# A change to a kernel

A Trainium2 kernel in raw Bass. Each change is traced through the code before it is run; then its result is given, and at the end why.

## The inputs

From the reference program:

~~~python
D_MODEL = 1024
BATCH = 1
SEQ = 256
DEPTH = 2
CHUNK = 64
Q_BLOCK = 128
N_MEM = 256
H_A = 4
DQK_A = 64
DV_A = 2 * DQK_A
H_B = 4
DH_B = 64
LEFT_CHUNKS = 8
REL_MAX = 128
H_C = 4
DH_C = 64
H_IDX = 8
D_IDX = 64
TOPK_MAX = 256
D_MIX = H_A * DV_A + H_B * DH_B + H_C * DH_C
SPLITS = (H_A * 2 * DQK_A, H_A * 2 * DQK_A, H_A * DV_A,
          H_B * DH_B, H_B * DH_B, H_B * DH_B,
          H_C * DH_C, H_C * DH_C, H_C * DH_C,
          H_IDX * D_IDX, D_IDX, H_IDX)
N_IN = sum(SPLITS)
H_X = 4
DH_X = D_MODEL // H_X
D_FF = 2816
N_EXPERTS = 8
TOP_K = 2
D_FF_E = 3584
ALPHA = (2.0 * DEPTH) ** 0.25
BETA = (8.0 * DEPTH) ** -0.25
LN_EPS = 1e-5
RMS_EPS = 1e-6
NEG_INF = -1e30
kernel_name = "hybrid_chunk_causal_diff_band_dsa_moe_encoder"
_drawn_inputs = setup_inputs
def setup_inputs(seed: int = 0) -> dict:
    key = jax.random.key(seed)
    ks = jax.random.split(key, 27)
    def nrm(k, shape, scale):
        return jax.random.normal(k, shape, jnp.float32) * scale
    n_dense = (DEPTH + 1) // 2
    n_moe = DEPTH // 2
    return {
        'x': nrm(ks[0], (BATCH, SEQ, D_MODEL), 1.0),
        'mem': nrm(ks[1], (BATCH, N_MEM, D_MODEL), 1.0),
        'w_in': nrm(ks[2], (DEPTH, D_MODEL, N_IN), D_MODEL ** -0.5),
        'lam_q1': nrm(ks[3], (DEPTH, DQK_A), 0.1),
        'lam_k1': nrm(ks[4], (DEPTH, DQK_A), 0.1),
        'lam_q2': nrm(ks[5], (DEPTH, DQK_A), 0.1),
        'lam_k2': nrm(ks[6], (DEPTH, DQK_A), 0.1),
        'diff_norm_g': 1.0 + nrm(ks[7], (DEPTH, DV_A), 0.02),
        'rel_bias': nrm(ks[8], (DEPTH, H_B, 2 * REL_MAX + 1), 0.1),
        'w_out': nrm(ks[9], (DEPTH, D_MIX, D_MODEL), D_MIX ** -0.5 * BETA),
        'ln1_g': 1.0 + nrm(ks[10], (DEPTH, D_MODEL), 0.02),
        'ln1_b': nrm(ks[11], (DEPTH, D_MODEL), 0.02),
        'xattn_wq': nrm(ks[12], (DEPTH, D_MODEL, D_MODEL), D_MODEL ** -0.5),
        'xattn_wk': nrm(ks[13], (DEPTH, D_MODEL, D_MODEL), D_MODEL ** -0.5),
        'xattn_wv': nrm(ks[14], (DEPTH, D_MODEL, D_MODEL), D_MODEL ** -0.5),
        'xattn_wo': nrm(ks[15], (DEPTH, D_MODEL, D_MODEL), D_MODEL ** -0.5 * BETA),
        'ln2_g': 1.0 + nrm(ks[16], (DEPTH, D_MODEL), 0.02),
        'ln2_b': nrm(ks[17], (DEPTH, D_MODEL), 0.02),
        'ffn_w1': nrm(ks[18], (n_dense, D_MODEL, D_FF), D_MODEL ** -0.5),
        'ffn_w3': nrm(ks[19], (n_dense, D_MODEL, D_FF), D_MODEL ** -0.5),
        'ffn_w2': nrm(ks[20], (n_dense, D_FF, D_MODEL), D_FF ** -0.5 * BETA),
        'moe_router': nrm(ks[21], (n_moe, D_MODEL, N_EXPERTS), D_MODEL ** -0.5),
        'moe_w1': nrm(ks[22], (n_moe, N_EXPERTS, D_MODEL, D_FF_E), D_MODEL ** -0.5),
        'moe_w3': nrm(ks[23], (n_moe, N_EXPERTS, D_MODEL, D_FF_E), D_MODEL ** -0.5),
        'moe_w2': nrm(ks[24], (n_moe, N_EXPERTS, D_FF_E, D_MODEL), D_FF_E ** -0.5 * BETA),
        'ln3_g': 1.0 + nrm(ks[25], (DEPTH, D_MODEL), 0.02),
        'ln3_b': nrm(ks[26], (DEPTH, D_MODEL), 0.02),
    }
def setup_inputs(seed=0):
    import zlib
    import numpy as np
    out = dict(_drawn_inputs(seed))
    spreads = {}
    factors = {'diff_norm_g': 5.533, 'rel_bias': 7.602}
    for name, (base, spread) in spreads.items():
        noise = np.random.default_rng([zlib.crc32(name.encode()), seed]).standard_normal(out[name].shape)
        drawn = base * np.exp(spread * noise) if base else spread * noise
        out[name] = __import__('jax').numpy.asarray(drawn.astype(out[name].dtype))
    for name, factor in factors.items():
        out[name] = (out[name] * factor).astype(out[name].dtype)
    return out
~~~

## The kernel

This version passes the check below. Parts that the changes do not touch are left out, as marked.

~~~python
import math
from contextlib import ExitStack
import numpy as np
import concourse.bass as bass
from concourse import mybir
P = 128
F32 = mybir.dt.float32
F32R = mybir.dt.float32r
BF16 = mybir.dt.bfloat16
I32 = mybir.dt.int32
ALU = mybir.AluOpType
ACT = mybir.ActivationFunctionType
AX = mybir.AxisListType.X
CHUNK = 64
H_A, DQK_A = 4, 64
DV_A = 2 * DQK_A
H_B, DH_B = 4, 64
H_C, DH_C = 4, 64
# ... lines 19 to 41 left out
PLAN = [
# ... lines 43 to 47 left out
    ("scores", "A0"), ("max", "A0"), ("scores", "A1"), ("max", "A1"), ("exp", "A0"),
    ("tile", "QB", "a"), ("select", 1, 1), ("exp", "A1"),
# ... lines 50 to 52 left out
    ("scores", "B0"), ("scores", "C0"), ("max", "B0"), ("max", "C0"), ("exp", "B0"), ("exp", "C0"),
# ... lines 54 to 84 left out
def through(group):
    return GROUPS.index("C0" if group == "B0" else group) + 1
def hybrid_encoder(nc, x, mem, w_in, lam_q1, lam_k1, lam_q2, lam_k2, diff_norm_g, rel_bias, w_out,
                   ln1_g, ln1_b, xattn_wq, xattn_wk, xattn_wv, xattn_wo, ln2_g, ln2_b,
                   ffn_w1, ffn_w3, ffn_w2, moe_router, moe_w1, moe_w3, moe_w2, ln3_g, ln3_b, out):
    _, SEQ, D = x.shape
# ... lines 91 to 105 left out
    slopes = [2.0 ** (-8.0 * i / (H_A + H_C)) for i in range(1, H_A + H_C + 1)]
# ... lines 107 to 110 left out
    M_QA, M_KA, M_QB, M_KB, M_QC, M_KC, M_QI, M_KI = 0, 4, 8, 10, 12, 14, 12, 16
    M_ALL = 17
# ... lines 113 to 121 left out
    with ExitStack() as ctx:
# ... lines 123 to 126 left out
        PS = ctx.enter_context(nc.psum_tensor("PS", [P, 8, 512], F32))
        floats = {}
        arena_at = 0
        for name, n in (("RAW", SLOTS * PIECE), ("SPH", SLOTS * PIECE), ("SPL", SLOTS * PIECE),
                        ("QK", M_ALL * SEQ), ("VN", TB * D), ("KX", KT * N_MEM), ("VX", TB * D),
                        ("XTH", KT * SEQ), ("XTL", KT * SEQ), ("YMH", KT * N_MEM), ("YML", KT * N_MEM),
                        ("E", 3072), ("PT", 3072), ("H", TB * D)):
            floats[name] = arena_at
            arena_at += n
        sb("arena", [P, arena_at])
        arena_base = nc.sbuf_base - 4 * arena_at
        def over(name, shape, dt=F32, region=None, at=0):
            return nc.alloc_sbuf_tensor_at(name, shape, dt, offset=arena_base + 4 * (floats[region or name] + at))
        RAW = over("RAW", [P, SLOTS * PIECE])
        SPH = over("SPH", [P, SLOTS * PIECE], F32R)
        SPL = over("SPL", [P, SLOTS * PIECE], F32R)
        QK = over("QK", [P, M_ALL, SEQ])
        H = over("H", [P, TB, D])
        N = sb("N", [P, TB, D])
        VN = over("VN", [P, TB, D])
        KX = over("KX", [P, KT, N_MEM])
        VX = over("VX", [P, TB, D])
        XTH = over("XTH", [P, KT, SEQ], F32R)
        XTL = over("XTL", [P, KT, SEQ], F32R)
        YMH = over("YMH", [P, KT, N_MEM], F32R)
        YML = over("YML", [P, KT, N_MEM], F32R)
        E = over("E", [P, 3072])
        PT = over("PT", [P, 3072])
        WI = sb("WI", [P, TB, H_IDX])
        GB = sb("GB", [P, 2, D])
        HK = sb("HK", [P, 2, H_B, P])
        iden = sb("iden", [P, P])
        flip8 = sb("flip8", [P, P])
        idenb = sb("idenb", [P, P], BF16)
        slopeI = sb("slopeI", [P, H_A + H_C, P], BF16)
        dist = sb("dist", [P, 2 * P], BF16)
        maskB = sb("maskB", [P, P], BF16)
        maskI = sb("maskI", [P, 2 * P])
        selb = sb("selb", [P, 3 * P], BF16)
        LG = sb("LG", [P, 6, KT])
        LB = sb("LB", [P, 6, KT])
        gain = sb("gain", [P, DEPTH])
        neglam = sb("neglam", [P, DEPTH])
        lam_work = sb("lam_work", [P, 4 * DEPTH])
        st = sb("st", [P, TB, 2, 6])
        mv = sb("mv", [P, TB, 2])
        var = sb("var", [P, TB])
        rstd = sb("rstd", [P, TB])
        mhalf = sb("mhalf", [P, 4])
        top8 = sb("top8", [P, 8])
        mx = sb("mx", [P, 8, 8])
        nmx = sb("nmx", [P, 8, 8])
        sums = sb("sums", [P, 8, 8])
        rs = sb("rs", [P, 8, 8])
        mix = sb("mix", [P, 4])
        ss = sb("ss", [P, 4])
        rms = sb("rms", [P, 4])
        wi_turned = PT[:, 0:SEQ]
        isc = PT[:, 2048:2048 + 2 * P]
        work = PT[:, 2304:2304 + 2 * P]
        sq = PT[:, 2560:3072].rearrange("p (h d) -> p h d", h=4)
        stage = over("stage", [P, KT * N_MEM], F32, "KX")
        stage_lam, stage_iota, stage_gain, stage_sq = (stage[:, 0:512], stage[:, 512:768], stage[:, 768:768 + DV_A],
                                                       stage[:, 1024:1280])
        rows_g, rows_b = PT[0:6 * KT, 0:P], PT[0:6 * KT, P:2 * P]
        TURN = [PT[:, 1024 + 512 * k:1536 + 512 * k] for k in range(4)]
        EV = {
            "A0": E[:, 0:1024].rearrange("p (h k) -> p h k", k=P),
            "A1": E[:, 1024:3072].rearrange("p (h k) -> p h k", k=2 * P),
            "B0": E[:, 0:512].rearrange("p (h k) -> p h k", k=P),
            "C0": E[:, 512:1024].rearrange("p (h k) -> p h k", k=P),
            "B1": E[:, 1024:2048].rearrange("p (h k) -> p h k", k=2 * P),
            "C1": E[:, 2048:3072].rearrange("p (h k) -> p h k", k=2 * P),
            "X0": E[:, 0:1024].rearrange("p (h k) -> p h k", k=2 * P),
            "X1": E[:, 1024:2048].rearrange("p (h k) -> p h k", k=2 * P),
        }
        DOT = {1: E[:, 1024:3072].rearrange("p (h k) -> p h k", k=2 * P),
               0: E[:, 0:1024].rearrange("p (h k) -> p h k", k=P)}
        def heads(ap):
            return ap.rearrange("p (h k) -> p h k", k=P)
        PTV = {"TB0": heads(PT[:, 0:512]), "TC0": heads(PT[:, 512:1024]),
               "TA0": heads(PT[:, 1024:1536]), "TA1": heads(PT[:, 1536:2048]), "TA2": heads(PT[:, 2048:2560]),
               "TB1": heads(PT[:, 1024:1536]), "TB2": heads(PT[:, 1536:2048]),
# ... lines 210 to 222 stand in the diff
        def maps_of(group):
            return 8 if group[0] == "A" else 4
        def place(h, n):
            return (h % 2) * (n // 2) + h // 2
        DOTS = {1: PS[:, 0:4, :].rearrange("p b (m k) -> p (b m) k", k=2 * P),
                0: PS[:, 4:6, :].rearrange("p b (m k) -> p (b m) k", k=P)}
        def tile_bank(name):
            return PS[:, 6 + TILE_AT[name] % 2, :]
        R1 = {"a": VN, "b": KX}
        R3 = {"a": VX, "b": over("R3b", [P, PIECE], F32, "QK", 0)}
        R2 = {"a": over("R2a", [P, PIECE], F32, "QK", PIECE), "b": over("R2b", [P, PIECE], F32, "RAW", 0)}
        flat = {"R1a": over("R1a_flat", [P, PIECE], F32, "VN"), "R1b": over("R1b_flat", [P, PIECE], F32, "KX"),
                "R3a": over("R3a_flat", [P, PIECE], F32, "VX"), "R3b": R3["b"]}
        first_free, second_free, third_free = [slice(g % SLOTS * PIECE, (g % SLOTS + 1) * PIECE)
                                               for g in (ALL - 3, ALL - 2, ALL - 1)]
        S1H = {"a": SPH[:, first_free], "b": SPH[:, third_free]}
        S1L = {"a": SPL[:, first_free], "b": SPL[:, third_free]}
        S3H = {"a": SPH[:, second_free], "b": over("S3bh", [P, PIECE], F32R, "E")[:]}
        S3L = {"a": SPL[:, second_free], "b": over("S3bl", [P, PIECE], F32R, "PT", 1024)[:]}
        S2H = {"a": over("S2ah", [P, PIECE], F32R, "H")[:], "b": over("S2bh", [P, PIECE], F32R, "E", PIECE)[:]}
        S2L = {"a": over("S2al", [P, PIECE], F32R, "QK", PIECE)[:], "b": over("S2bl", [P, PIECE], F32R, "RAW", 0)[:]}
        HRH = over("HRH", [P, TB, D], F32R, "YMH")
        HRL = over("HRL", [P, TB, D], F32R, "YML")
        XGH = over("XGH", [P, KT, P], F32R, "XTH")
        XGL = over("XGL", [P, KT, P], F32R, "XTL")
        ONE = over("ONE", [P, TB, P], F32R, "RAW", PIECE)
        TURNED = over("TURNED", [P, 4, FE], F32R, "RAW", PIECE + TB * P)
        HTH = {"a": TURNED[:, 0, :], "b": TURNED[:, 1, :]}
        HTL = {"a": TURNED[:, 2, :], "b": TURNED[:, 3, :]}
        after_turned = PIECE + TB * P + 4 * FE
        small = over("small", [P, 4 * FE + 4 * P + D], F32, "RAW", after_turned)
        SIL = {"a": small[:, 0:FE], "b": small[:, FE:2 * FE]}
        HID = {"a": small[:, 2 * FE:3 * FE], "b": small[:, 3 * FE:4 * FE]}
        GATED = small[:, 1024:1280].rearrange("p (b s) -> p b s", b=TB)
        GATEDT = small[:, 1280:1536]
        YE = small[:, 1536:2560]
        tables_at = after_turned + 4 * FE + 4 * P + D
        FSIL = E[:, 0:512]
        FHID = E[:, 512:1024]
        FHH = over("FHH", [P, 2, SEQ], F32R, "E", 1024)
        FHL = over("FHL", [P, 2, SEQ], F32R, "E", 1536)
        iota_s = sb("iota_s", [P, 2 * P])
        before = sb("before", [P, P])
        ones = sb("ones", [P, P])
        router = sb("router", [P, KT, N_EXPERTS])
        logit = over("logit", [P, TB, 16], F32, "RAW", tables_at)
        best = over("best", [P, TB, 8], F32, "RAW", tables_at + 32)
        take1 = over("take1", [P, TB, 8], F32, "RAW", tables_at + 48)
        take2 = over("take2", [P, TB, 8], F32, "RAW", tables_at + 64)
        left1 = over("left1", [P, TB, 16], F32, "RAW", tables_at + 80)
        left2 = over("left2", [P, TB, 16], F32, "RAW", tables_at + 112)
        chosen = sb("chosen", [P, TB, N_EXPERTS])
        gate = sb("gate", [P, TB, N_EXPERTS])
        gtmp = sb("gtmp", [P, TB, N_EXPERTS])
        gw = sb("gw", [P, TB, 4])
        rank = sb("rank", [P, TB, N_EXPERTS])
        cand = sb("cand", [1, N_EXPERTS])
        ctmp = sb("ctmp", [1, N_EXPERTS])
        full = sb("full", [1, 4])
        fulli = sb("fulli", [1, 4], I32)
        s_x = sem("s_x")
        s_mem = sem("s_mem")
        s_rows = sem("s_rows")
        s_lam = sem("s_lam")
        s_table = sem("s_table")
        s_table_out = sem("s_table_out")
        s_router = sem("s_router")
        s_keys = sem("s_keys")
        s_out = sem("s_out")
        out_ready = sem("out_ready")
        pool_done = sem("pool_done")
        iden_ready = sem("iden_ready")
        rows_blank = sem("rows_blank")
        columns_ready = sem("columns_ready")
        columns_done = sem("columns_done")
        mem_ready = sem("mem_ready")
        mem_done = sem("mem_done")
        tail_done = sem("tail_done")
        dist_done = sem("dist_done")
        lam_ready = sem("lam_ready")
# ... lines 303 to 370 left out
        scratch = nc.dram_tensor("rel_tail", [DEPTH * H_B, 2 * P], F32, kind="Internal")
# ... lines 372 to 418 left out
        def _(sp):
# ... lines 420 to 449 left out
            def feed_forward():
# ... lines 451 to 458 left out
                piece(g % SLOTS, ffn_w1, slice(0, 2 * P), g - 2)
                piece((g + 1) % SLOTS, ffn_w3, slice(0, 2 * P), g - 1)
# ... lines 461 to 466 left out
                piece(g % SLOTS, ffn_w2, slice(D_FF - 2 * P, D_FF), g - 2)
# ... lines 468 to 504 left out
        def _(pool):
            o = Order(pool, order_pool)
            g = nc.gpsimd
            table = PT[0:DEPTH * H_B, 2 * P:2 * P + R]
            tail = PT[0:DEPTH * H_B, 768:768 + 2 * P]
# ... lines 510 to 519 left out
            o.link(g.memset(flip8[:], 0.0))
            o.link(g.affine_select(out=flip8[:], in_=flip8[:], compare_op=ALU.not_equal, fill=1.0 / SCALE,
                                   base=1 - P, pattern=[[1, P]], channel_multiplier=1))
            o.link(g.memset(idenb[:], 0.0))
            o.link(g.affine_select(out=idenb[:], in_=idenb[:], compare_op=ALU.not_equal, fill=1.0, base=0,
                                   pattern=[[-1, P]], channel_multiplier=1))
            o.link(g.memset(slopeI[:], 0.0))
            for j, s in enumerate(slopes):
                o.link(g.affine_select(out=slopeI[:, j, :], in_=slopeI[:, j, :], compare_op=ALU.not_equal,
# ... lines 529 to 535 left out
            o.link(g.memset(maskB[:], 0.0))
            o.link(g.memset(maskB[0:CHUNK, CHUNK:P], -FAR))
# ... lines 538 to 550 left out
            for layer in range(DEPTH):
                exp_done.wait(pool, layer, 0)
                near = bass.AP(rel_bias.tensor, 1, [[H_B * R, DEPTH], [1, P], [R, H_B], [1, P]])
                far = bass.AP(scratch, 0, [[H_B * 2 * P, DEPTH], [1, P], [2 * P, H_B], [1, P]])
                pool.dma_start(HK[:, 0], near[layer]).then_inc(hankel_loaded.sem, 16)
                pool.dma_start(HK[:, 1], far[layer]).then_inc(hankel_loaded.sem, 16)
                tile_taken["v"].wait(pool, layer, TAKEN["v"].index("KI") + 1)
                pool.dma_start(QK[D_IDX:2 * D_IDX, M_KI, :], QK[0:D_IDX, M_KI, :]).then_inc(s_keys, 16)
# ... lines 559 to 568 left out
        def _(pe):
            mm = pe.matmul
            def turn(dst, src, n=P):
                return pe.transpose(dst, src, iden[0:n, 0:n])
            def mm3(dst, wh, wl, xh, xl, start, stop):
                mm(dst, wh, xh, start=start, stop=False)
                mm(dst, wh, xl, start=False, stop=False)
                return mm(dst, wl, xh, start=False, stop=stop)
# ... lines 577 to 620 left out
            def rows_times(dst, weights, kind, layer):
                for b in range(TB):
                    for t in range(KT):
# ... lines 624 to 627 left out
                        last = mm(dst[:, b * 8:b * 8 + 8], TURN[k][:, c:c + P], weights(t),
# ... lines 629 to 639 left out
                taken("KI", layer)
                bank = begin("WI", layer)
                for b in range(TB):
                    last = pe.transpose(bank[:, b * 8:b * 8 + 8], wi_turned[D_IDX:SMALL, b * P:(b + 1) * P],
                                        iden[D_IDX:SMALL, D_IDX:SMALL])
                ready(last)
            def project_turned(name, g, XH, XL, layer):
                bank = begin(name, layer)
                WH, WL = [by_tiles(w) for w in parts(g)]
                for m in range(2):
                    c = slice(m * P, (m + 1) * P)
                    for t in range(KT):
                        if name == "QX0" and m == 0:
                            fresh(4, t, layer)
                        last = mm3(bank[:, m * SEQ:(m + 1) * SEQ], WH[:, t, c], WL[:, t, c], XH[:, t, :], XL[:, t, :],
                                   t == 0, t == KT - 1)
                ready(last)
            def rows_product(dsts, g, XH, XL, await_act=None):
                WH, WL = [by_tiles(w) for w in parts(g)]
                for b in range(TB):
                    r = slice(b * P, (b + 1) * P)
                    for t in range(KT):
                        if await_act:
                            await_act(b, t)
                        last = mm3(dsts[b], XH[:, t, r], XL[:, t, r], WH[:, t, :], WL[:, t, :], t == 0, t == KT - 1)
                    yield last
            def project_rows(name, g, XH, XL, layer):
                bank = begin(name, layer)
                for last in rows_product([bank[:, 0:256], bank[:, 256:512]], g, XH, XL):
                    pass
                ready(last)
            def accumulate(name, layer):
                j = int(name[2])
                if name == "WX0":
                    exp_done.wait(pe, layer, 8)
                def await_outputs(b, t):
                    if name == "WO0" and t % 4 == 0:
                        taken(f"Y{'AB'[t // 4]}{b}", layer)
                    elif name == "WX0" and b == 0 and t % 2 == 0:
                        taken(f"OX{t // 2}", layer)
                c = slice((j % 2) * 256, (j % 2) * 256 + 256)
                dsts = [PS[:, 2 * (j // 2) + b, c] for b in range(TB)]
                for last in rows_product(dsts, FIRST[layer] + PIECE_AT[name], XTH, XTL, await_outputs):
                    last.then_inc(acc_ready.sem, 1)
            def group_free(group, layer):
                if group == "A0":
                    relu_done.wait(pe, layer, 2)
                elif group == "A1":
                    relu_done.wait(pe, layer, 1)
                elif group in ("B0", "C0"):
                    exp_done.wait(pe, layer, 1)
                elif group in ("B1", "C1"):
                    exp_done.wait(pe, layer, 2)
                elif group == "X0":
                    exp_done.wait(pe, layer, 4)
                else:
                    sum_done.wait(pe, layer, 4)
            def made(ins):
                ins.then_inc(scores_ready.sem, 1)
            def index_dots(b, layer):
                if b == 1:
                    for name in ("QI0", "QI1"):
                        taken(name, layer)
                    pe.wait_ge(s_keys, 16 * (layer + 1))
                    sum_done.wait(pe, layer, 0)
                    if layer == 0:
                        pe.wait_ge(columns_done, 3)
                        pe.wait_ge(mem_done, 1)
                for h in range(H_IDX):
                    r = slice(64 * (h % 2), 64 * (h % 2) + 64)
                    last = mm(DOTS[b][:, place(h, H_IDX), :], QK[r, M_QI + h // 2, b * P:(b + 1) * P],
                              QK[r, M_KI, 0:NKEYS[b]], start=True, stop=True)
                last.then_inc(dots_ready.sem, 1)
            def scores_a(b, layer):
                group = f"A{b}"
                if b == 0:
                    if layer == 0:
                        pe.wait_ge(pool_done, 1)
                        pe.wait_ge(dist_done, 1)
                    taken("KA0", layer)
# ... lines 720 to 732 stand in the diff
                if b == 0:
                    hankel_loaded.wait(pe, layer, 1)
                    taken("KB", layer)
                group_free(group, layer)
# ... lines 737 to 748 stand in the diff
                group_free(group, layer)
                selected.wait(pe, layer, b + 1)
                if b == 0:
                    taken("KC", layer)
                n = NKEYS[b]
# ... lines 754 to 764 stand in the diff
                    taken("KX3", layer)
                group_free(f"X{b}", layer)
                for h in range(H_X):
                    if b == 0:
                        taken(f"QX{h}", layer)
                    for c in range(2):
                        last = mm(score(f"X{b}", h), QK[:, 2 * h + c, b * P:(b + 1) * P], KX[:, 2 * h + c, :],
                                  start=(c == 0), stop=(c == 1))
                made(last)
            def turn_probs(name, group, k, layer):
                if group[0] == "A":
                    probs_ready.wait(pe, layer, 1 + int(group[1]))
                elif group[0] == "X":
                    probs_ready.wait(pe, layer, 3 + int(group[1]))
                else:
                    exp_done.wait(pe, layer, 4 if group[1] == "0" else 6)
                bank = begin(name, layer)
                for h in range(4):
                    i = place(h, 4) if group[0] in "BC" else h
                    src = EV[group][:, i, k * P:(k + 1) * P]
                    last = turn(bank[:, h * P:(h + 1) * P], src)
                ready(last)
            def values_a(b, layer):
                bank = begin(f"OA{b}", layer)
                halves = ["TA0"] if b == 0 else ["TA1", "TA2"]
                for name in ["VA0", "VA1"] + halves:
                    taken(name, layer)
                for h in range(H_A):
                    for k, part in enumerate(halves):
                        last = mm(bank[:, h * P:(h + 1) * P], PTV[part][:, h, :], VN[:, k, h * P:(h + 1) * P],
                                  start=(k == 0), stop=(k == len(halves) - 1))
                ready(last)
            def values_bc(b, layer):
                bank = begin(f"OBC{b}", layer)
                for name in ["VC"] + (["TB0", "TC0"] if b == 0 else ["TB1", "TB2", "TC1", "TC2"]):
                    taken(name, layer)
                for g, off in (("B", 512), ("C", 768)):
                    halves = [f"T{g}0"] if b == 0 else [f"T{g}1", f"T{g}2"]
                    for h in range(4):
                        c = off - 512 + h * 64
                        for k, part in enumerate(halves):
                            last = mm(bank[:, c:c + 64], PTV[part][:, h, :],
                                      VN[:, k, off + h * 64:off + (h + 1) * 64],
                                      start=(k == 0), stop=(k == len(halves) - 1))
                ready(last)
            def values_x(h, layer):
                if h == 0:
                    for name in ("TX2", "TX3", "VX2", "VX3"):
                        taken(name, layer)
                bank = begin(f"OX{h}", layer)
                for c in range(2):
                    for k in range(2):
                        last = mm(bank[:, c * SEQ:(c + 1) * SEQ], VX[:, k, (2 * h + c) * P:(2 * h + c + 1) * P],
                                  PX[:, k, h, :], start=(k == 0), stop=(k == 1))
                ready(last)
            def turn_outputs(name, layer):
                b, off = int(name[2]), 0 if name[1] == "A" else 4
                rows_done.wait(pe, layer, b + 1)
                bank = begin(name, layer)
                for m in range(4):
                    last = turn(bank[:, m * P:(m + 1) * P], N[:, b, (off + m) * P:(off + m + 1) * P])
                ready(last)
            def tile(name, layer):
                kind, i = name[:2], int(name[-1]) if name[-1].isdigit() else 0
                g = FIRST[layer] + PIECE_AT[name] if name in PIECE_AT else None
                if kind in ("HT", "HX", "HF"):
                    turned_rows(name, layer)
                elif name == "KI":
                    if layer == 0:
                        turn_memory()
                    project_small(g, layer)
                elif name == "WI":
                    head_weights(layer)
                elif kind == "KX":
                    project_turned(name, g, YMH, YML, layer)
                elif kind in ("QI", "QA", "KA", "QB", "KB", "QC", "KC", "QX"):
                    project_turned(name, g, XTH, XTL, layer)
                elif kind == "VX":
                    project_rows(name, g, YMH, YML, layer)
                elif kind[0] == "V":
# ... lines 845 to 858 left out
            def body(layer):
                pe.wait_ge(ffn_hidden, layer * PAIRS)
                for step in PLAN:
# ... lines 862 to 866 left out
                    elif kind == "scores":
                        {"A": scores_a, "B": scores_b, "C": scores_c, "X": scores_x}[name[0]](int(name[1]), layer)
# ... lines 869 to 871 left out
            def feed_forward():
                FIRST_FFN = len(PIECES)
                def up(slot, split, bank, signal, first=False):
                    pe.wait_ge(lo_done, split)
                    r = slice(slot * PIECE, (slot + 1) * PIECE)
                    WH, WL = by_tiles(SPH[:, r]), by_tiles(SPL[:, r])
                    for m in range(2):
                        c = slice(m * P, (m + 1) * P)
# ... lines 880 to 885 left out
                def down(slot, split, made_, first=False, final=False):
                    pe.wait_ge(lo_done, split)
                    pe.wait_ge(ffn_lo, made_)
                    r = slice(slot * PIECE, (slot + 1) * PIECE)
                    WH, WL = by_rows(SPH[:, r]), by_rows(SPL[:, r])
                    for b in range(TB):
                        for f in range(2):
                            for half in range(2):
                                c = slice(half * HALF, (half + 1) * HALF)
                                q = slice(b * P, (b + 1) * P)
# ... lines 896 to 916 left out
            def mixture():
# ... lines 918 to 921 left out
                mm(PS[:, 5, 0:8], before[:], chosen[:, 0, :], start=True, stop=True)
                mm(PS[:, 5, 8:16], before[:], chosen[:, 1, :], start=True, stop=False)
                mm(PS[:, 5, 8:16], ones[:], chosen[:, 0, :], start=False, stop=True)
                mm(PS[:, 5, 16:24], ones[:], chosen[:, 0, :], start=True, stop=False)
                mm(PS[:, 5, 16:24], ones[:], chosen[:, 1, :], start=False, stop=True).then_inc(rank_ready, 1)
                pe.wait_ge(rank_done, 1)
                pe.wait_ge(rows_hi, 1)
                def gather(n, part):
# ... lines 930 to 932 left out
                    for q, bank in enumerate((2, 4) if part == 0 else (6, 3)):
# ... lines 934 to 941 left out
                        for t in range(4):
                            c = slice((4 * q + t) * P, (4 * q + t + 1) * P)
                            for b in range(TB):
                                last = mm(PS[:, bank, t * P:(t + 1) * P], rows[:, b, c], ONE[:, b, :],
# ... lines 946 to 966 left out
                def down(c, k, first=False, final=False):
# ... lines 968 to 970 left out
                    for f in range(2):
                        r = slice(f * P, (f + 1) * P)
                        for half in range(2):
                            q = slice(half * HALF, (half + 1) * HALF)
# ... lines 975 to 981 left out
                def item(n, ahead, besides=None):
# ... lines 983 to 1017 left out
                    for i, bank in enumerate((7, 0, 1, 6)):
                        half, b = i // 2, i % 2
                        mm(PS[:, bank, :], GATEDT[:, b * P:(b + 1) * P],
# ... lines 1021 to 1043 left out
        def destination(name):
# ... lines 1045 to 1047 left out
            turned = {"QI": M_QI + 2 * i, "QA": M_QA + 2 * i, "KA": M_KA + 2 * i, "QB": M_QB, "KB": M_KB,
                      "QC": M_QC, "KC": M_KC}
            if kind in turned:
                return QK[:, turned[kind]:turned[kind] + 2, :], two
# ... lines 1052 to 1059 left out
            if kind == "QX":
                return QK[:, 2 * i:2 * i + 2, :], two
# ... lines 1062 to 1069 left out
        def split_places(name):
# ... lines 1071 to 1073 left out
            m = slice(0, 4) if kind == "YA" else slice(4, 8)
            q = slice(i * P, (i + 1) * P)
# ... lines 1076 to 1088 left out
        def _(act):
# ... lines 1090 to 1154 left out
            def exps(group, layer):
                i = GROUPS.index(group)
                max_done.wait(act, layer, max(through(group), i + 1))
                for m in range(maps_of(group)):
                    last = a.activation(EV[group][:, m, :], score(group, m), ACT.Exp, bias=nmx[:, i, m:m + 1],
# ... lines 1160 to 1202 left out
            def feed_forward():
                def split_ring(slot, loads, held, uses):
                    act.wait_ge(raw_loaded[slot], loads)
                    act.wait_ge(held, uses)
                    r = slice(slot * PIECE, (slot + 1) * PIECE)
# ... lines 1208 to 1319 left out
        def _(dve):
# ... lines 1321 to 1346 left out
            def tables():
                dve.wait_ge(mem_hi, 1)
                for i in range(KT // 2):
                    m = slice(2 * i, 2 * i + 2)
# ... lines 1351 to 1362 left out
                t8 = slice(0, DEPTH * H_B)
# ... lines 1364 to 1367 left out
                o.link(v.scalar_tensor_tensor(out=dist[:], in0=stage_iota, scalar=-1.0, in1=stage_iota, op0=ALU.mult,
                                              op1=ALU.max))
                v.memset(dist[0:CHUNK, P + CHUNK:2 * P], FAR).then_inc(dist_done, 1)
# ... lines 1371 to 1403 left out
            def take(name, layer):
                tile_ready.wait(dve, layer, TILE_AT[name] + 1)
                bank = tile_bank(name)
                if name == "KI":
                    v.tensor_copy(QK[0:D_IDX, M_KI, :], bank[0:D_IDX, 0:SEQ])
# ... lines 1409 to 1425 left out
            def select(b, part, layer):
                n = NKEYS[b]
                score, rest = isc[:, 0:n], work[:, 0:n]
                if part == 0:
# ... lines 1430 to 1432 left out
                    for h in range(H_IDX):
                        o.link(v.scalar_tensor_tensor(out=score, in0=DOT[b][:, place(h, H_IDX), :],
                                                      scalar=WI[:, b, h:h + 1],
                                                      in1=maskI[:, 2 * P - n:] if h == 0 else score,
# ... lines 1437 to 1439 left out
                for i in range((part - 1) * rounds, part * rounds):
                    o.link(v.max(top8[:], score if i == 0 else rest))
                    o.link(v.match_replace(rest, top8[:], score if i == 0 else rest, GONE))
# ... lines 1443 to 1445 left out
                o.link(v.tensor_scalar(score, score, 0.5 * NEG_INF, -FAR, ALU.is_le, ALU.mult))
                keys = selb[:, 0:P] if b == 0 else selb[:, P:3 * P]
                v.tensor_tensor(keys, rest, score, ALU.min).then_inc(selected.sem, 1)
# ... lines 1449 to 1462 left out
            def mix_maps(b, layer):
                group = f"A{b}"
                i = inverse_sums(group, layer)
                pair = lambda t, m: t[:, i, m * H_A:(m + 1) * H_A]
                o.link(v.scalar_tensor_tensor(out=mix[:], in0=pair(sums, 0), scalar=neglam[:, bass.ds(layer, 1)],
                                              in1=pair(rs, 1), op0=ALU.mult, op1=ALU.mult))
                for h in range(H_A):
                    e0, e1 = EV[group][:, h, :], EV[group][:, H_A + h, :]
# ... lines 1471 to 1473 left out
            def rows_a(b, layer):
                name = f"OA{b}"
                tile_ready.wait(dve, layer, TILE_AT[name] + 1)
                i = GROUPS.index(f"A{b}")
                rows = N[:, b, 0:512].rearrange("p (h d) -> p h d", h=H_A)
                r0 = rs[:, i, 0:H_A].rearrange("p (h u) -> p h u", u=1).to_broadcast([P, H_A, DV_A])
# ... lines 1480 to 1486 left out
                o.link(v.tensor_tensor(rows, rows, rms[:].rearrange("p (h u) -> p h u", u=1)
                                       .to_broadcast([P, H_A, DV_A]), ALU.mult))
# ... lines 1489 to 1600 left out
            def feed_forward(layer):
                o = Order(dve, order_ffn)
                def split_ring(slot, made_):
                    dve.wait_ge(hi_done, made_)
                    r = slice(slot * PIECE, (slot + 1) * PIECE)
# ... lines 1606 to 1640 left out
            def mixture(layer):
# ... lines 1642 to 1645 left out
                EIGHT = slice(0, N_EXPERTS)
# ... lines 1647 to 1814 left out
~~~

## The check

Each version is built for the chip and then run in the instruction-level simulator with its race detector on. The run must end, and the outputs must be finite and agree with the reference within bounds. A version can fail by a data race, a semaphore race, a deadlock, NaN or inf, wrong values, a read of memory that it has not written, or a refusal by the build. The simulator fills memory that was never written with NaN and refuses most reads of bytes that still belong to an earlier tile.

## Change 1, to the kernel above

~~~diff
--- before.py
+++ after.py
@@ -210,13 +210,13 @@
                "TC1": heads(PT[:, 2048:2560]), "TC2": heads(PT[:, 2560:3072])}
         PX = PT[:, 0:2048].rearrange("p (t h q) -> p t h q", t=2, h=H_X)
         def scores(group):
-            bank, n, a, b, keys = {"A0": (4, 2, 0, 512, P), "A1": (0, 4, 0, 512, 2 * P),
-                                   "B0": (4, 2, 0, 256, P), "C0": (4, 2, 256, 512, P),
+            if group[0] == "A":
+                banks = PS[:, 4:6, :] if group == "A0" else PS[:, 0:4, :]
+                return banks.rearrange("p b c -> p (b c)").rearrange("p (h m k) -> p m h k", h=H_A, m=2)
+            bank, n, a, b, keys = {"B0": (4, 2, 0, 256, P), "C0": (4, 2, 256, 512, P),
                                    "B1": (0, 2, 0, 512, 2 * P), "C1": (2, 2, 0, 512, 2 * P),
                                    "X0": (4, 2, 0, 512, 2 * P), "X1": (0, 2, 0, 512, 2 * P)}[group]
-            if n == 2:
-                return PS[:, bank:bank + 2, a:b].rearrange("p b (m k) -> p b m k", k=keys)
-            return PS[:, bank:bank + 4, :].rearrange("p (a b) (m k) -> p a (b m) k", a=2, k=keys)
+            return PS[:, bank:bank + n, a:b].rearrange("p b (m k) -> p b m k", k=keys)
         def score(group, i):
             S = scores(group)
             return S[:, i // S.shape[2], i % S.shape[2], :]
@@ -720,13 +720,16 @@
                     taken("KA1", layer)
                 group_free(group, layer)
                 n = NKEYS[b]
-                for i in range(2 * H_A):
-                    h, m = i // 2, i % 2
-                    r = slice(64 * m, 64 * m + 64)
-                    S = score(group, m * H_A + h)
-                    mm(S, QK[r, M_QA + h, b * P:(b + 1) * P], QK[r, M_KA + h, 0:n],
-                       start=True, stop=False)
-                    last = mm(S, slopeI[:, 2 * h, :], dist[:, 2 * P - n:], start=False, stop=True)
+                for h in range(H_A):
+                    for m in range(2):
+                        mm(score(group, m * H_A + h), slopeI[:, 2 * h, :], dist[:, 2 * P - n:],
+                           start=(m == 0 and (b == 1 or h % 2 == 0)), stop=False)
+                for h in (0, 1, 2, 3):
+                    for m in range(2):
+                        i = (h + 2 * m) % H_A
+                        r = slice(64 * m, 64 * m + 64)
+                        last = mm(score(group, m * H_A + i), QK[r, M_QA + i, b * P:(b + 1) * P],
+                                  QK[r, M_KA + i, 0:n], start=False, stop=(h > 1 if b == 1 else h == 3))
                 made(last)
             def scores_b(b, layer):
                 group = f"B{b}"
@@ -737,12 +740,13 @@
                 n = NKEYS[b]
                 for h in range(H_B):
                     S = score(group, place(h, H_B))
+                    for k in range(b + 1):
+                        mm(S[:, k * P:(k + 1) * P], HK[:, b - k, h, :], flip8[:], start=(h < 2 and k == 0), stop=False)
+                    mm(S[:, b * P:n], idenb[:], maskB[:], start=False, stop=False)
+                for h in range(H_B):
                     r = slice(64 * (h % 2), 64 * (h % 2) + 64)
-                    mm(S, QK[r, M_QB + h // 2, b * P:(b + 1) * P], QK[r, M_KB + h // 2, 0:n],
-                       start=True, stop=False)
-                    for k in range(b + 1):
-                        mm(S[:, k * P:(k + 1) * P], HK[:, b - k, h, :], flip8[:], start=False, stop=False)
-                    last = mm(S[:, b * P:n], idenb[:], maskB[:], start=False, stop=True)
+                    last = mm(score(group, place(h, H_B)), QK[r, M_QB + h // 2, b * P:(b + 1) * P],
+                              QK[r, M_KB + h // 2, 0:n], start=False, stop=(h > 1))
                 made(last)
             def scores_c(b, layer):
                 group = f"C{b}"
@@ -754,11 +758,12 @@
                 chosen_keys = selb[:, 0:P] if b == 0 else selb[:, P:3 * P]
                 for h in range(H_C):
                     S = score(group, place(h, H_C))
+                    mm(S, slopeI[:, 2 * h + 1, :], dist[:, 2 * P - n:], start=(h < 2), stop=False)
+                    mm(S, idenb[:], chosen_keys, start=False, stop=False)
+                for h in range(H_C):
                     r = slice(64 * (h % 2), 64 * (h % 2) + 64)
-                    mm(S, QK[r, M_QC + h // 2, b * P:(b + 1) * P], QK[r, M_KC + h // 2, 0:n],
-                       start=True, stop=False)
-                    mm(S, slopeI[:, 2 * h + 1, :], dist[:, 2 * P - n:], start=False, stop=False)
-                    last = mm(S, idenb[:], chosen_keys, start=False, stop=True)
+                    last = mm(score(group, place(h, H_C)), QK[r, M_QC + h // 2, b * P:(b + 1) * P],
+                              QK[r, M_KC + h // 2, 0:n], start=False, stop=(h > 1))
                 made(last)
             def scores_x(b, layer):
                 if b == 0:
~~~

### Trace

1. The hunks, in order.
- Hunk 1, `scores`: A0 (banks 4–5) and A1 (banks 0–3) get the layout `p (h m k) -> p m h k`. B, C and X keep their banks and columns.
- Hunk 2, `scores_a`: all `slopeI`×`dist` matmuls come first with selective `start`, then the QK matmuls with `start=False` in the order `i = (h + 2*m) % H_A`.
- Hunk 3, `scores_b`: the `HK`/`flip8` and `maskB` matmuls come first with `start=(h < 2 and k == 0)`, then QK.
- Hunk 4, `scores_c`: `slopeI` and `chosen_keys` come first with `start=(h < 2)`, then QK.
- No semaphore count changes; `made(last)` stays once per group.

2. Hunk 1, addresses. `score(group, m*4+h)` is `S[:, m, h, :]`, since `S.shape[2]` is 4.
- A0: 1024 columns, k=128, offset h*256+m*128. Heads 0 and 1 sit in bank 4, heads 2 and 3 in bank 5.
- A1: 2048 columns, k=256, offset h*512+m*256. Head h fills bank h.
- No output crosses a bank. Banks are adjacent in `PS` `[P, 8, 512]`, so `(b c)` merges.
- `exps` reads `score(group, m)` and `nmx[:, i, m]`, so the logical index still means map m, head h. The max step is left out. `scores()` still returns `[p, 2, 4, k]` in the same logical order, so a reader that goes through it sees the same maps.

3. Hunk 2, written-bits. The Trainium skill, in "PSUM — Partial Sum Buffer", states that a first matmul clears the bits (not the data) of its whole 2 KiB bank over the written quadrants, and that a later matmul adds where the bit is set and overwrites where it is clear.
- b=0: `start` is true at (h=0, m=0) in bank 4 and at (h=2, m=0) in bank 5. Each is the first write to its bank. (0,1), (1,0) and (1,1) find clear bits and overwrite.
- b=1: `start` is true at m=0 for every h, once per bank. m=1 overwrites columns 256:512.
- The QK loop visits (m=0, i=h) and (m=1, i=(h+2)%4). That is all 8 maps once, each added onto the bias. `QK[r, M_QA + i]` and `M_KA + i` match the map index.
- `stop` for b=0, h=3: (m=0, i=3) is the last write to bank 5 and (m=1, i=1) the last to bank 4. For b=1, the last writes are h=2 for banks 2 and 0 and h=3 for banks 3 and 1, all with `h > 1`.
- The A sums come out whole.

4. Hunk 2, row tiles. Do two 64-row matmuls on different row tiles write one bank together?
- Neighbours with b=0: h=0 gives rows 0:64 in bank 4 (i=0), then rows 64:128 in bank 5 (i=2). h=1 gives rows 0:64 in bank 4, then rows 64:128 in bank 5. h=2 gives rows 0:64 in bank 5 (i=2), directly after rows 64:128 in bank 5 (i=3).
- So the last matmul of h=1 and the first of h=2 come from different row tiles, hit bank 5, and have no semaphore between them.
- The same page states that different row tiles must not write one bank at the same time and that software must keep them apart. This is a possible bank conflict in A0.
- With b=1 the banks run 0,2,1,3,2,0,3,1. Adjacent matmuls differ in bank; bank 2 is written from rows 64:128 at position 2 and from rows 0:64 at position 5.
- In the old code, m=0 and m=1 lay in different banks.
- The suspicion stays open as possible only. How close two such writes must be for the detector to flag them, the Trainium skill does not say.

5. Hunk 3, B by hand. `place(h, 4)` gives 0, 2, 1, 3 for h=0..3.
- B0 has shape `[p, 2, 2, 128]` over columns 0:256. h=0 is bank 4 columns 0:128, h=1 bank 5 columns 0:128, h=2 bank 4 columns 128:256, h=3 bank 5 columns 128:256.
- `start` is true at h=0 and h=1 with k=0, the first write per bank. h=2 and h=3 overwrite on clear bits. `maskB` adds onto the columns just written.
- B1, banks 0–1: k=0 writes columns 0:128 of the map, k=1 overwrites 128:256 on clear bits, and `maskB` adds on `S[:, 128:256]`.
- In the QK loop, `r` follows h%2, and so does the bank, so each bank sees only one row tile.
- The earlier first use of `HK` is covered by `hankel_loaded.wait(pe, layer, 1)`.

6. Hunk 4, C by hand, and its sharing with B0.
- C0 uses columns 256:512 of banks 4–5. `start=(h < 2)` clears the bits of both whole banks, B0's columns included.
- `PLAN` has `("scores", "B0"), ("scores", "C0")`, so all B0 matmuls are issued earlier. The Trainium skill, in "TensorE: Matmul & The Clock Gate", states that matmuls start and end in program order. B0's data stays, and nothing accumulates on it afterwards.
- Could VectorE read B0 while PE writes C0 into the same banks? `through("B0")` counts up to `"C0"`, and that function is unchanged. The max step's wait is left out.
- h=2 and h=3 overwrite on clear bits, then `chosen_keys` and QK add. `selected.wait(pe, layer, b + 1)` precedes the read of `selb`.
- The C sums are right.

7. Waits. Each function keeps `group_free` ahead of its first PSUM write. `dist_done` and `pool_done` are awaited before A0's first matmul in layer 0. `last` is still the final matmul of each group, so `scores_ready` fires after every write of the group. The new layout uses the same banks, so `relu_done` and `exp_done` guard the same bytes. No wait was removed.

8. Numerics. The bias now lands first and QK is added to it in fp32. Masked entries stay near `-FAR`. Unmasked entries differ only by rounding order.

9. Builder. Several matmuls now begin their columns with `start=False`, and several end with `stop=False`. The PSUM rule permits one `start` per bank over disjoint columns, and `stop` has no hardware effect. Here `start` and `stop` fall once per bank for B and C. In A0, `stop` falls on the last write of each bank. Operands and dtypes are the same as before.

10. Weighing. The written-bits give correct sums in all six groups, and the waits are intact. The riskiest new access is the pair in A0: (h=1, m=1, i=3) followed by (h=2, m=0, i=2), two row tiles writing bank 5 back to back with disjoint columns. No line separates them. `i = (h + 2 * m) % H_A` keeps the pairs within one h apart but not the pair across h=1 and h=2. The rule of step 4 is broken on the printed lines, and it would be met at A0 of layer 0, before B or C run. The forecast is a PSUM bank conflict, with a pass as the runner-up if the detector does not track row tiles.

Verdict before the run: it fails with a data race (chance of passing: 42 in 100).

### Result

The version failed with a data race.

~~~text
PsumBankConflict: PSUM bank conflict (core 0): PE WRITE(PS) and the earlier PE WRITE(PS) both use PSUM bank 5, partitions 0-31, and nothing orders them: the earlier instruction is PE instruction #377 and engine PE is only synchronized with PE instructions through #365. PSUM collision: two Tensor Engine matmuls from different row tiles (stationary operands at SBUF partitions 64 and 0, tiling mode 64x128) write the same PSUM bank quadrant (partitions 0-127 and 0-127) without ordering. The PE array runs different row tiles of one tiling mode concurrently; on trn2 this is NRT error 1004 (PSUM_COLLISION) at 4 or more fp32 columns per matmul and silently wrong sums at 1-2 columns.
Prior Instruction I-1249 :  PE Matmult out=[dt.float32@PS_set+2944:[[4096, 128], [1, 128]]] in=[dt.float32@QK_52_set+280320:[[4352, 64], [1, 128]], dt.float32@QK_52_set+279296:[[4352, 64], [1, 128]]] start_tensor_calc=False stop_tensor_calc=False tile_size=(64, 128) tile_position=(64, 0) 
Current Instruction I-1250 :  PE Matmult out=[dt.float32@PS_set+2560:[[4096, 128], [1, 128]]] in=[dt.float32@QK_52_set+1536:[[4352, 64], [1, 128]], dt.float32@QK_52_set+512:[[4352, 64], [1, 128]]] start_tensor_calc=False stop_tensor_calc=False tile_size=(64, 128) tile_position=(0, 0) 
~~~

## Trying a fix

Steps 4 and 10 found it: bank 5's earlier write from SBUF partition 64 is `(h=1, m=1, i=3)`, the later one from 0 is `(h=2, m=0, i=2)`. `p (h m k)` also lets A1 share banks between row tiles. Each map `m` needs its own banks.

~~~diff
--- before.py
+++ after.py
@@ -213,5 +213,5 @@
             if group[0] == "A":
                 banks = PS[:, 4:6, :] if group == "A0" else PS[:, 0:4, :]
-                return banks.rearrange("p b c -> p (b c)").rearrange("p (h m k) -> p m h k", h=H_A, m=2)
+                return banks.rearrange("p b c -> p (b c)").rearrange("p (m h k) -> p m h k", h=H_A, m=2)
             bank, n, a, b, keys = {"B0": (4, 2, 0, 256, P), "C0": (4, 2, 256, 512, P),
                                    "B1": (0, 2, 0, 512, 2 * P), "C1": (2, 2, 0, 512, 2 * P),
@@ -724,5 +724,5 @@
                     for m in range(2):
                         mm(score(group, m * H_A + h), slopeI[:, 2 * h, :], dist[:, 2 * P - n:],
-                           start=(m == 0 and (b == 1 or h % 2 == 0)), stop=False)
+                           start=(h % 2 == 0 if b == 1 else h == 0), stop=False)
                 for h in (0, 1, 2, 3):
                     for m in range(2):
@@ -730,5 +730,5 @@
                         r = slice(64 * m, 64 * m + 64)
                         last = mm(score(group, m * H_A + i), QK[r, M_QA + i, b * P:(b + 1) * P],
-                                  QK[r, M_KA + i, 0:n], start=False, stop=(h > 1 if b == 1 else h == 3))
+                                  QK[r, M_KA + i, 0:n], start=False, stop=(h % 2 == 1 if b == 1 else h == 3))
                 made(last)
             def scores_b(b, layer):
~~~

Map 0 now fills bank 4 or banks 0 and 1, map 1 bank 5 or banks 2 and 3, so no bank sees both row tiles within a QK run. The start falls on each bank's first bias write: h=0 for A0, h=0 and h=2 for A1. The stop falls on each bank's last QK write. B and C already separate tiles by bank. The remaining risk is a hidden rule on open groups or left-out readers. Chance of passing: 88 in 100.

The patched version passed the check.

The pass bears out step 10's pair; the patched version was not run on a chip. The patch cures the fault: it adds no wait and moves each map `m` to its own banks, while the bias-first order and `i = (h + 2 * m) % H_A` stay. It gives up keeping both maps of a head in one bank. The same edit gives each A1 bank QK writes from one row tile; no run showed a conflict in A1.

## Why change 1 failed

The Trainium skill, in "PSUM — Partial Sum Buffer", states that different row tiles may not write one bank at the same time and that software must separate them. Queue order alone does not. Before the change, `p b (m k) -> p b m k` and `p a (b m) k` gave the two maps separate banks, so each bank received QK writes from one 64-row tile. At 128 columns a chip is exposed to error 1004.

The trace in hindsight. Step 4 decided it, and step 10 chose the pair that the run reported. The result settles the doubt in step 4: the check tracks row tiles and flags this adjacent pair.

The run stopped in A0, so whether A1's spaced reuse of its banks would be flagged, such as bank 2 at positions 2 and 5, was not run. The patched version does not have that reuse, since each A1 bank there gets one row tile.

Steps 2 and 6 leaned on the left-out max step and said so.

To carry over. When a change remaps PSUM outputs or reorders matmuls whose operands take 64 partitions or fewer, list bank, quadrants and row tile for every matmul in issue order, across loop trips. Check that no quadrant of a bank gets writes from two row tiles of one tiling mode without a wait that covers the earlier write, or an explicit drain, between them.
